# A change to a kernel

A Trainium2 kernel in Tile for eight cores. Each change is traced through the code before it is run; then its result is given, and at the end why.

## The inputs

From the reference program:

~~~python
D_MODEL = 1024
BATCH = 1
SEQ = 1024
DEPTH = 1
N_META = 16
CHUNK = 64
EPS = 1e-6
HG_HEADS = 4
HG_DIM = 128
HG_WIDTH = HG_HEADS * HG_DIM
GD_HEADS = 4
GD_DK = 128
GD_DV = 128
CONV_W = 4
N_GROUPS = 4
EXPERTS_PER_GROUP = 8
N_EXPERTS = N_GROUPS * EXPERTS_PER_GROUP
TOP_K_FINE = 2
D_FF_EXPERT = 512
MOE_BLOCK = 128
PROJ_SIZES = (HG_WIDTH, HG_WIDTH, HG_WIDTH, HG_WIDTH,
              GD_HEADS * GD_DK, GD_HEADS * GD_DK, GD_HEADS * GD_DV, GD_HEADS * GD_DV,
              GD_HEADS, GD_HEADS, D_MODEL, D_MODEL)
D_PROJ = sum(PROJ_SIZES)
kernel_name = 'hybrid_hgrn2_gdn_hmoe_block'
_drawn_inputs = setup_float32
def setup_float32(seed: int = 0) -> dict:
    key = jax.random.key(0)
    ks = jax.random.split(key, 24)
    f32 = jnp.float32
    nrm = lambda k, shape, scale: jax.random.normal(k, shape, f32) * scale
    dt = jnp.exp(jax.random.uniform(ks[7], (DEPTH, GD_HEADS), f32, math.log(1e-3), math.log(1e-1)))
    return {
        'x': nrm(ks[0], (BATCH, SEQ, D_MODEL), 1.0),
        'meta_tokens': nrm(ks[1], (N_META, D_MODEL), 1.0),
        'hg_lb_logits': nrm(ks[2], (DEPTH + 1, HG_WIDTH), 0.5),
        'norm_mix_g': 1.0 + nrm(ks[3], (DEPTH, D_MODEL), 0.01),
        'w_in': nrm(ks[4], (DEPTH, D_MODEL, D_PROJ), D_MODEL ** -0.5),
        'gd_conv_w': nrm(ks[5], (DEPTH, CONV_W, 2 * GD_HEADS * GD_DK + GD_HEADS * GD_DV), CONV_W ** -0.5),
        'gd_A_log': jnp.log(jax.random.uniform(ks[6], (DEPTH, GD_HEADS), f32, 1.0, 16.0)),
        'gd_dt_bias': dt + jnp.log(-jnp.expm1(-dt)),
        'hg_norm_g': 1.0 + nrm(ks[8], (DEPTH, HG_DIM), 0.01),
        'gd_norm_g': 1.0 + nrm(ks[9], (DEPTH, GD_DV), 0.01),
        'hg_up': nrm(ks[10], (DEPTH, HG_WIDTH, D_MODEL), HG_WIDTH ** -0.5),
        'gd_up': nrm(ks[11], (DEPTH, GD_HEADS * GD_DV, D_MODEL), (GD_HEADS * GD_DV) ** -0.5),
        'w_out': nrm(ks[12], (DEPTH, D_MODEL, D_MODEL), D_MODEL ** -0.5),
        'norm_ffn_g': 1.0 + nrm(ks[13], (DEPTH, D_MODEL), 0.01),
        'router_group_w': nrm(ks[14], (DEPTH, D_MODEL, N_GROUPS), D_MODEL ** -0.5),
        'router_group_b': nrm(ks[15], (DEPTH, N_GROUPS), 0.01),
        'router_expert_w': nrm(ks[16], (DEPTH, D_MODEL, N_EXPERTS), D_MODEL ** -0.5),
        'router_expert_b': nrm(ks[17], (DEPTH, N_EXPERTS), 0.01),
        'w_gate': nrm(ks[18], (DEPTH, N_EXPERTS, D_MODEL, D_FF_EXPERT), D_MODEL ** -0.5),
        'w_up': nrm(ks[19], (DEPTH, N_EXPERTS, D_MODEL, D_FF_EXPERT), D_MODEL ** -0.5),
        'w_down': nrm(ks[20], (DEPTH, N_EXPERTS, D_FF_EXPERT, D_MODEL), D_FF_EXPERT ** -0.5),
        'final_norm_g': 1.0 + nrm(ks[21], (D_MODEL,), 0.01),
    }
def setup_float32(seed=0):
    import zlib
    import numpy as np
    out = dict(_drawn_inputs(seed))
    spreads = {}
    factors = {'norm_mix_g': 13.736,
     'hg_norm_g': 37.228,
     'gd_norm_g': 31.992,
     'router_group_b': 64.0,
     'router_expert_b': 32.584,
     'final_norm_g': 30.106,
     'norm_ffn_g': 8.0,
     'router_group_w': 3.304,
     'router_expert_w': 3.322,
     'w_gate': 3.111,
     'w_up': 2.895,
     'w_down': 2.9}
    for name, (base, spread) in spreads.items():
        noise = np.random.default_rng([zlib.crc32(name.encode()), seed]).standard_normal(out[name].shape)
        drawn = base * np.exp(spread * noise) if base else spread * noise
        out[name] = jnp.asarray(drawn.astype(out[name].dtype))
    for name, factor in factors.items():
        out[name] = (out[name] * factor).astype(out[name].dtype)
    return out
def setup_inputs():
    return {k: jnp.asarray(v).astype(jnp.bfloat16) for k, v in setup_float32(0).items()}
~~~

## The kernel

This version passes the check below. Parts that the changes do not touch are left out, as marked.

~~~python
import numpy as np
import concourse.bass as bass
from concourse import mybir
from concourse.kernels.custom_comms.mesh import tile_mesh_allgather_device, tile_mesh_alltoall_device
AF = mybir.ActivationFunctionType
OP = mybir.AluOpType
AX = mybir.AxisListType
F32 = mybir.dt.float32
BF = mybir.dt.bfloat16
I32 = mybir.dt.int32
G8 = [list(range(8))]
EPS = 1e-6
DBG = None
FILL = 1.1
NS = 384
WIN = 160
def input_shard_spec():
    return {}
def kernel(tc, ins, outs):
    nc = tc.nc
    pid = nc.partition_id()
    V, A, PE, PL, SP = nc.vector, nc.scalar, nc.tensor, nc.gpsimd, nc.sync
    evn = [0]
    def evac(out, in_):
        evn[0] += 1
        if evn[0] % 2:
            V.tensor_copy(out, in_)
        else:
            A.copy(out, in_)
    from contextlib import ExitStack
    with ExitStack() as top:
# ... lines 32 to 35 left out
        def bank(shape, dt=F32, p=None):
            if p is None:
                bk[0] += 1
                p = bk[0] % 4
            return pps[p].tile(shape, dt, name="b")
        idf = cp.tile([128, 128], F32, name="idf")
        PL.memset(idf[:], 1.0)
        PL.affine_select(idf[:], idf[:], [[-1, 128]], OP.is_equal, 0.0, base=0, channel_multiplier=1)
        idb = cp.tile([128, 128], BF, name="idb")
        V.tensor_copy(idb[:], idf[:])
        incl = cp.tile([128, 128], F32, name="incl")
        PL.memset(incl[:], 1.0)
        PL.affine_select(incl[:], incl[:], [[1, 128]], OP.is_ge, 0.0, base=0, channel_multiplier=-1)
        sgt = cp.tile([128, 128], F32, name="sgt")
        PL.memset(sgt[:], 1.0)
        PL.affine_select(sgt[:], sgt[:], [[-1, 128]], OP.is_gt, 0.0, base=0, channel_multiplier=1)
        ones = cp.tile([128, 128], F32, name="ones")
        PL.memset(ones[:], 1.0)
        mhalf = cp.tile([128, 16], F32, name="mhalf")
        V.memset(mhalf[:], -0.5)
        lnh = cp.tile([128, 1], F32, name="lnh")
        V.memset(lnh[:], -0.6931471805599453)
        def rsqrt(dst, src, scale, eps):
            n0, n1 = src.shape
            V.tensor_scalar(dst, src, scale, eps, OP.mult, OP.add)
            PL.tensor_tensor(dst, dst, mhalf[0:n0, 0:n1], OP.pow)
        pc = top.enter_context(tc.sbuf_pool(name="pc", bufs=1))
        h2 = pc.tile([128, 1024], F32, name="h2")
        xn = [pc.tile([128, 512], BF, name=f"xn{k}") for k in range(2)]
        wf = pc.tile([128, 4, 8], F32, name="wf")
        Ms = pc.tile([128, 32], F32, name="Ms")
# ... lines 67 to 69 left out
        xa = pq.tile([128, 1024], BF, name="xa")
        oT = pq.tile([128, 8, 2, 128], BF, name="oT")
        sgm_ = pq.tile([128, 2, 2, 4, 128], F32, name="sgm_")
# ... lines 73 to 77 left out
        gmb = xs_.tile([128, 1024], BF, name="gmb")
        A.dma_start(out=gmb[:], in_=ins["norm_mix_g"][0:1, :].partition_broadcast(128))
        w_in = ins["w_in"][0].rearrange("(kb p) n -> p kb n", p=128)
        xm = xs_.tile([22, 1024], BF, name="xm")
        SP.dma_start(out=xm[0:16, :], in_=ins["meta_tokens"][:, :])
        SP.dma_start(out=xm[19:22, :], in_=ins["meta_tokens"][13:16, :])
        m0 = mx.tile([128, 2], F32, name="m0")
        hoff = ((pid + 7) % 8) * 128 + 125
        SP.dma_start(out=xm[16:19, :], in_=ins["x"][0, bass.ds(hoff, 3), :])
        SP.dma_start(out=xa[:], in_=ins["x"][0, bass.ds(pid * 128, 128), :])
        SP.dma_start(out=m0[:, 0:1], in_=m0tab[0:1, bass.ds(pid, 1)].partition_broadcast(128))
        rows = xs_.tile([64, 128], BF, name="rows")
        A.dma_start(out=rows[0:48, :], in_=ins["gd_conv_w"][0].rearrange("r (b k) -> (r b) k", k=128))
        A.dma_start(out=rows[48:56, :], in_=ins["hg_lb_logits"][:, :].rearrange("r (h k) -> (r h) k", k=128))
        A.dma_start(out=rows[56:64, :], in_=ins["norm_ffn_g"][0].rearrange("(kb k) -> kb k", k=128))
        w8 = mx.tile([128, 8, 8], BF, name="w8")
        A.dma_start(out=w8[:], in_=w_in[:, :, 4096:4104])
        ad = mx.tile([128, 2, 4], BF, name="ad")
        A.dma_start(out=ad[:, 0, :], in_=ins["gd_A_log"][0:1, :].partition_broadcast(128))
        A.dma_start(out=ad[:, 1, :], in_=ins["gd_dt_bias"][0:1, :].partition_broadcast(128))
        def wblk(off):
            t = ring.tile([128, 8, 512], BF, name="w")
            SP.dma_start(out=t[:], in_=w_in[:, :, off:off + 512])
            return t
        def ldexp(dst, src, i, e):
            SP.dma_start(out=dst[:, i], in_=ins[src][0, bass.ds(pid + 8 * e, 1)].rearrange("o (kb p) f -> p (o kb) f", p=128))
        blk = {}
        for nm, off in (("gk", 2560), ("gq", 2048), ("gv", 3072)):
            blk[nm] = wblk(off)
        gnb = mx.tile([128, 2, 128], BF, name="gnb")
        rwb = pb.tile([128, 8, 36], BF, name="rwb")
        rbias = pb.tile([128, 36], BF, name="rbias")
        gfb = pb.tile([128, 1024], BF, name="gfb")
        gfin = pb.tile([128, 1024], BF, name="gfin")
# ... lines 112 to 117 left out
        SP.dma_start(out=rwb[:, :, 0:4], in_=ins["router_group_w"][0].rearrange("(kb p) n -> p kb n", p=128))
        SP.dma_start(out=rwb[:, :, 4:36], in_=ins["router_expert_w"][0].rearrange("(kb p) n -> p kb n", p=128))
        SP.dma_start(out=rbias[:, 0:4], in_=ins["router_group_b"][0:1, :].partition_broadcast(128))
        SP.dma_start(out=rbias[:, 4:36], in_=ins["router_expert_b"][0:1, :].partition_broadcast(128))
        SP.dma_start(out=gfb[:], in_=ins["norm_ffn_g"][0:1, :].partition_broadcast(128))
        SP.dma_start(out=gfin[:], in_=ins["final_norm_g"][:].unsqueeze(0).partition_broadcast(128))
        hup = ring.tile([128, 4, 1024], BF, name="w")
        SP.dma_start(out=hup[:], in_=ins["hg_up"][0].rearrange("(h p) n -> p h n", p=128))
        gup = ring.tile([128, 4, 1024], BF, name="w")
        SP.dma_start(out=gup[:], in_=ins["gd_up"][0].rearrange("(h p) n -> p h n", p=128))
        wos = []
        for n in range(2):
            t = ring.tile([128, 8, 512], BF, name="w")
            SP.dma_start(out=t[:], in_=ins["w_out"][0].rearrange("(h p) n -> p h n", p=128)[:, :, n * 512:(n + 1) * 512])
            wos.append(t)
        xh = mx.tile([128, 8, 147], BF, name="xh")
        xl = mx.tile([128, 8, 147], BF, name="xl")
        for src, n in ((xa, 128), (xm, 22)):
            junk = xs_.tile([128, 1024], BF, name=f"junk{n}")
            s1 = xs_.tile([128, 1], F32, name=f"s1{n}")
# ... lines 138 to 142 left out
            xf = xs_.tile([128, 1024], F32, name=f"xf{n}")
# ... lines 144 to 147 left out
            hi = xs_.tile([128, 1024], BF, name=f"hi{n}")
            lo = xs_.tile([128, 1024], BF, name=f"lo{n}")
# ... lines 150 to 163 left out
            if n == 22:
                V.tensor_scalar(m0[:, 1:2], m0[:, 0:1], -1.0, 1.0, OP.mult, OP.add)
                for dst, pt in ((xh, pts[0]), (xl, pts[1])):
                    V.tensor_copy(dst[:, :, 0:16], pt[:, :, 0:16])
                    tmp = xs_.tile([128, 8, 3], BF, name="tmp")
                    V.tensor_scalar_mul(tmp[:], pt[:, :, 19:22], m0[:, 0:1])
                    V.scalar_tensor_tensor(dst[:, :, 16:19], pt[:, :, 16:19], m0[:, 1:2], tmp[:], OP.mult, OP.add)
        pt = bank([128, 64], BF, 2)
        PE.transpose(pt[:], rows[:], idb[0:64, 0:64])
        rowf = pb.tile([128, 64], F32, name="rowf")
# ... lines 174 to 177 left out
        wgs = [top.enter_context(tc.sbuf_pool(name="pg0", bufs=1, side="right")).tile([128, 2, 8, 512], BF, name="wg0")]
        for e in range(2):
            ldexp(wgs[0], "w_gate", e, e)
        rm = mx.tile([128, 4], F32, name="rm")
        PL.memset(rm[:], 1.0)
        PL.affine_select(rm[:], rm[:], [[-32, 4]], OP.is_ge, 0.0, base=0, channel_multiplier=1)
        PL.affine_select(rm[:], rm[:], [[32, 4]], OP.is_ge, 0.0, base=31, channel_multiplier=-1)
        def blockmask(dst, n):
            PL.memset(dst[:], 1.0)
            d3 = dst[:].rearrange("p (a b) -> p a b", b=n)
            PL.affine_select(d3, d3, [[-n, 128 // n], [0, n]], OP.is_ge, 0.0, base=0, channel_multiplier=1)
            PL.affine_select(d3, d3, [[n, 128 // n], [0, n]], OP.is_ge, 0.0, base=n - 1, channel_multiplier=-1)
        bms = {}
        for n in (8, 16, 32, 64):
            bms[n] = mx.tile([128, 128], BF, name=f"bm{n}")
            blockmask(bms[n], n)
        mo = []
        for n in (8, 16, 32, 64):
            d = mx.tile([128, 128], BF, name=f"mo{n}")
            PL.tensor_sub(d[:], (bms[2 * n] if n < 64 else ones)[:], bms[n][:])
            mo.append(d)
        sup = mx.tile([128, 5, 128], BF, name="sup")
        sut = pb.tile([128, 128], F32, name="sut")
# ... lines 201 to 204 left out
        sgm = mx.tile([128, 128], F32, name="sgm")
        PL.tensor_mul(sgm[:], sgt[:], bms[32][:])
        sel = mx.tile([16, 4, 2, 16], F32, name="sel")
# ... lines 208 to 225 left out
        def proj_t(pts, w):
            pt = bank([128, 512], F32, 3)
            pts.append(pt)
            n = 0
            for xx in (xh, xl):
                for kb in range(8):
                    PE.matmul(pt[:], xx[:, kb, 19:147], w[:, kb, :], start=n == 0, stop=n == 15)
                    n += 1
                    yield 512 / 1950
        def run(gen, us=1e9):
            while us > 0:
                d = next(gen, None)
                if d is None:
                    return False
                us -= d
            return True
        SG = mx.tile([128, 8, 128], F32, name="SG")
        csf = mx.tile([128, 2056], F32, name="csf")
# ... lines 244 to 246 left out
        crec = mx.tile([128, 8, 257], F32, name="crec")
        hat = mx.tile([128, 4, 128], F32, name="hat")
        gp_cm = ExitStack()
        gp = gp_cm.enter_context(tc.sbuf_pool(name="gp", bufs=1))
        def t640(nm):
            return gp.tile([128, 640], F32, name=nm)
        Y = {}
        def conv(pts, j):
# ... lines 255 to 266 left out
            y = gp.tile([128, 5, 128], F32, name=f"y{j}")
# ... lines 268 to 275 left out
        pt = bank([128, 24], F32, 2)
# ... lines 277 to 286 left out
        bm_ = gp.tile([16, 8], F32, name="bm_")
        V.tensor_copy(bm_[:], pt[0:16, 8:16])
        bga = gp.tile([128, 2, 5], F32, name="bga")
# ... lines 290 to 292 left out
        pt = bank([128, 8], F32, 2)
# ... lines 294 to 297 left out
        beta = gp.tile([128, 5], F32, name="beta")
        A.activation(beta[:], bga[:, 0, :], AF.Tanh, scale=0.5)
        V.tensor_scalar(beta[:], beta[:], 0.5, 0.5, OP.mult, OP.add)
        adf = gp.tile([128, 2, 5], F32, name="adf")
# ... lines 302 to 305 left out
        eA = gp.tile([128, 5], F32, name="eA")
        A.activation(eA[:], adf[:, 0, :], AF.Exp)
        gx = gp.tile([128, 5], F32, name="gx")
        V.tensor_add(gx[:], bga[:, 1, :], adf[:, 1, :])
        ga = gp.tile([128, 5], F32, name="ga")
# ... lines 311 to 313 left out
        gg = gp.tile([128, 5], F32, name="gg")
        V.scalar_tensor_tensor(gg[:], gx[:], 0.0, ga[:], OP.max, OP.add)
        V.scalar_tensor_tensor(gg[:], gg[:], -1.0, eA[:], OP.mult, OP.mult)
        nrm = gp.tile([128, 9], F32, name="nrm")
        rkq = mx.tile([128, 9], F32, name="rkq")
        def norm(j, n5, al):
            o = 5 * (1 - j)
            pt = bank([128, 5], F32, 2)
            sq = t640(al)[:].rearrange("p (a b) -> p a b", b=128)
            A.activation(sq[:, 0:n5], Y[j][:, 0:n5], AF.Square)
            for c in range(n5):
                PE.matmul(pt[:, c:c + 1], sq[:, c, :], ones[:, 0:1], start=True, stop=True)
            V.tensor_scalar(nrm[:, o:o + n5], pt[:, 0:n5], 4 * EPS, 1.0 if j else 128.0, OP.add, OP.mult)
            PL.tensor_tensor(rkq[:, o:o + n5], nrm[:, o:o + n5], mhalf[:, 0:n5], OP.pow)
        rk = rkq[:, 0:5]
        rinv = gp.tile([128, 5], F32, name="rinv")
        br = gp.tile([128, 5], F32, name="br")
        brr = gp.tile([128, 5], F32, name="brr")
# ... lines 332 to 340 left out
        GR = ((0, 2), (2, 4), (4, 5))
        pt = bank([128, 10], F32, 2)
# ... lines 343 to 345 left out
        ec = gp.tile([128, 10], F32, name="ec")
# ... lines 347 to 350 left out
        qT, kT = Y[0], Y[1]
        def mm(f, c0, c1, width=128, p=None):
            pt = bank([128, c1 - c0, width], F32, p)
            for c in range(c0, c1):
                f(pt[:, c - c0, :], c)
            return pt
        kt = gp.tile([128, 5, 128], F32, name="kt")
        vt = gp.tile([128, 5, 128], F32, name="vt")
        kd = gp.tile([128, 5, 128], F32, name="kd")
        bkv = gp.tile([128, 4, 128], F32, name="bkv")
        rts = gp.tile([128, 5, 128], F32, name="rts")
        qg = mx.tile([128, 4, 128], F32, name="qg")
        aT = mx.tile([128, 4, 128], F32, name="aT")
        UT = gp.tile([128, 5, 128], F32, name="UT")
        wut = mx.tile([128, 5, 2, 128], F32, name="wut")
        def bcn(t, n):
            return t[:].unsqueeze(1).to_broadcast([128, n, 128])
        def gtile(nm, c0):
            nm = {"T": "E", "X": "D", "U2": "Mx", "D4": "U1", "rti": "D2", "lo2_": "lo0_", "lo3_": "lo1_"}.get(nm, nm)
            return gp.tile([128, 2 if c0 < 4 else 1, 128], F32, name=f"{nm}{c0}")
        def gdn(c0, c1):
            nn = c1 - c0
            sl = slice(c0, c1)
            R = slice(0, nn)
            real = c0 < 4
            p = {0: 0, 2: 1, 4: 2}[c0]
            def mmg(f, width=128):
                return mm(f, c0, c1, width, p)
# ... lines 379 to 397 left out
            L = gtile("L", c0)
            A.copy(L[:, R], pt[:])
            D = gtile("D", c0)
            E = gtile("E", c0)
# ... lines 402 to 413 left out
            def offdiag(n):
                lo = gtile(f"lo{n}_", c0)
                PL.tensor_mul(lo[:, R], L[:, R], bcn(mo[n], nn))
                los.append(lo)
# ... lines 418 to 437 left out
            for n in range(nlev):
                b_ = 8 << n
                def right(ap):
                    return ap.rearrange("p (a two b) -> p a two b", two=2, b=b_)[:, :, 1, :]
                pt = mmg(lambda o, c: PE.matmul(o, los[n][:, c - c0, :], right(UT[:, c, :]), start=True, stop=True), 64)
                X = gtile("X", c0)
                V.tensor_copy(X[:, R, 0:64], pt[:])
                pt = mmg(lambda o, c: PE.transpose(o, UT[:, c, :], idf[:]))
                T = gtile("T", c0)
# ... lines 447 to 482 left out
        def meta4(t):
            return t.rearrange("p (h t) -> p h t", t=32)[:, :, 16:32]
        hk = mx.tile([128, 5, 128], F32, name="hk")
        PL.memset(hk[:, 4, :], 0.0)
        hq = mx.tile([128, 4, 128], F32, name="hq")
        lbd = gp.tile([128, 4], F32, name="lbd")
        V.tensor_sub(lbd[:], rowf[:, 52:56], rowf[:, 48:52])
        oml = gp.tile([128, 4], F32, name="oml")
        A.activation(oml[:], lbd[:], AF.Tanh, scale=0.5)
        V.tensor_scalar(oml[:], oml[:], -0.25, -0.25, OP.mult, OP.add)
        msk = gp.tile([128, 5, 128], BF, name="msk")
# ... lines 494 to 496 left out
        hb = mx.tile([128, 5, 128], F32, name="hb")
        eb = mx.tile([128, 4, 128], F32, name="eb")
        hvt = mx.tile([128, 5, 128], F32, name="hvt")
        hqe = eb
        def gate_o(nm, h0, gi):
            pts = []
            yield from proj_t(pts, blk[nm])
            pt = pts[0]
            sgt_ = mx.tile([128, 512], F32, name="sgt_")
            A.activation(sgt_[:], pt[:], AF.Tanh, scale=0.5)
            SGv = SG[:, h0:h0 + 4, :]
            V.scalar_tensor_tensor(SGv, sgt_[:].rearrange("p (a b) -> p a b", b=128), 1.0, pt[:].rearrange("p (a b) -> p a b", b=128), OP.add, OP.mult)
            PL.tensor_mul(SGv, SGv, gnb[:, gi:gi + 1, :].to_broadcast([128, 4, 128]))
        def gate_m(nm, half, br_):
            pts = []
            yield from proj_T(pts, blk[nm], 19)
            for pr in range(2):
                A.activation(sgm_[:, half, br_, 2 * pr:2 * pr + 2, :], pts[pr][:, :, 19:147], AF.Tanh, scale=0.5)
# ... lines 515 to 580 left out
            def keys(i):
                n = 16 * (i + 1)
                kf = t640("Pz0" if i % 2 else "yy0")[:, 0:512].rearrange("p (a b) -> p a b", b=128)
                kfv = kf[:, :, 0:n]
                V.tensor_tensor(kfv, hb[:, 0:4, 16 * i + 7:16 * i + 8].to_broadcast([128, 4, n]), hb[:, 0:4, 0:n], OP.subtract)
                A.activation(kfv, kfv, AF.Exp)
                (PL if i % 2 else V).tensor_mul(kfv, kfv, hk[:, 0:4, 0:n])
                return kf
# ... lines 589 to 632 left out
        for c in range(7):
            tS = mx.tile([128, 128], F32, name="tS")
# ... lines 635 to 640 left out
        wgs.append(top.enter_context(tc.sbuf_pool(name="pg1", bufs=1, side="right")).tile([128, 2, 8, 512], BF, name="wg1"))
        p3 = mx_cm.enter_context(tc.sbuf_pool(name="p3", bufs=1))
        Sin = p3.tile([128, 8, 128], F32, name="Sin")
# ... lines 644 to 653 left out
        for g in range(2):
            o4 = o4s[g]
            jk = p3.tile([128, 128], F32, name="fin_j")
            s4 = p3.tile([128, 4], F32, name=f"fin_s{g}")
# ... lines 658 to 665 left out
            on = p3.tile([128, 4, 128], F32, name=f"fin_on{g}")
# ... lines 667 to 673 left out
        if DBG:
            DBG(tc, "oT", oT[:])
            DBG(tc, "csend", csend)
            DBG(tc, "Sin", Sin[:])
        mx_cm.close()
        pf = top.enter_context(tc.sbuf_pool(name="pf", bufs=1, side="right"))
        xc = [pf.tile([128, 4, 516 - 4 * k], BF, name=f"xc{k}") for k in range(2)]
        CT = pf.tile([128, 2, 4, 128], BF, name="CT")
        sutb = pf.tile([128, 128], BF, name="sutb")
        PL.tensor_copy(sutb[:], sut[:])
        onesb = pf.tile([128, 128], BF, name="onesb")
        PL.memset(onesb[:], 1.0)
        io1 = pf.tile([128, 4, 16], F32, name="io1")
        PL.iota(io1[:], [[16, 4], [1, 16]], base=1, channel_multiplier=0, allow_small_or_imprecise_dtypes=True)
        wu = pf.tile([128, 4, 8, 512], BF, name="wu")
        wd = pf.tile([128, 4, 4, 1024], BF, name="wd")
        for dst, src in ((wu, "w_up"), (wd, "w_down")):
            for e in range(4 if dst is wu else 1):
                ldexp(dst, src, e, e)
        with tc.sbuf_pool(name="pB", bufs=1) as p2:
            mh = p2.tile([128, 8, 128], BF, name="mh")
            ml = p2.tile([128, 8, 128], BF, name="ml")
# ... lines 696 to 709 left out
            for g in range(2):
                sl = slice(g * 4, g * 4 + 4)
                mg = p2.tile([128, 4, 128], F32, name=f"mg{g}")
                t = p2.tile([128, 4, 128], F32, name=f"mt{g}")
# ... lines 714 to 718 left out
            s2 = p2.tile([128, 2], F32, name="s2")
            jk = p2.tile([128, 512], F32, name="jk")
            for nh in range(2):
                sl = slice(nh * 512, nh * 512 + 512)
                pt = bank([128, 512])
                n = 0
                for g in range(2):
                    for w in (mh, ml):
                        for kb in range(g * 4, g * 4 + 4):
                            PE.matmul(pt[:], w[:, kb, :], wos[nh][:, kb, :], start=n == 0, stop=n == 15)
                            n += 1
                V.scalar_tensor_tensor(h2[:, sl], pt[:], 0.5, xa[:, sl], OP.mult, OP.add)
                A.activation(jk[:], h2[:, sl], AF.Square, accum_out=s2[:, nh:nh + 1])
            r2 = p2.tile([128, 1], F32, name="r2")
            V.tensor_add(r2[:], s2[:, 0:1], s2[:, 1:2])
            rsqrt(r2[:], r2[:], 1.0 / 1024, EPS)
            for k in range(2):
                sl = slice(k * 512, k * 512 + 512)
                V.scalar_tensor_tensor(xn[k][:], h2[:, sl], r2[:], gfb[:, sl], OP.mult, OP.mult)
            rw = p2.tile([128, 8, 36], F32, name="rw")
            V.tensor_tensor(rw[:], rwb[:], gf.unsqueeze(2).to_broadcast([128, 8, 36]), OP.mult)
            hT = p2.tile([128, 8, 128], F32, name="hT")
            for g in range(2):
# ... lines 742 to 748 left out
            lg = p2.tile([128, 36], F32, name="lg")
# ... lines 750 to 753 left out
            gmx = p2.tile([128, 1], F32, name="gmx")
            V.reduce_max(gmx[:], lg[:, 0:4], axis=AX.X)
            gs = p2.tile([128, 4], F32, name="gs")
            V.tensor_scalar(gs[:], lg[:, 0:4], gmx[:], None, OP.subtract)
            ge = p2.tile([128, 4], F32, name="ge")
            gsum = p2.tile([128, 1], F32, name="gsum")
            A.activation(ge[:], gs[:], AF.Exp, accum_out=gsum[:])
            gadd = p2.tile([128, 4], F32, name="gadd")
            V.tensor_scalar(gadd[:], lg[:, 0:4], gmx[:], -1e30, OP.is_lt, OP.mult)
            em = p2.tile([128, 4, 8], F32, name="em")
            V.tensor_tensor(em[:], lg[:, 4:36].rearrange("p (a b) -> p a b", b=8), gadd[:].unsqueeze(2).to_broadcast([128, 4, 8]), OP.add)
            m8_ = p2.tile([128, 8], F32, name="m8_")
            V.max(m8_[:], em[:].rearrange("p a b -> p (a b)"))
            V.tensor_scalar(Ms[:], em[:].rearrange("p a b -> p (a b)"), m8_[:, 1:2], None, OP.is_ge)
            Mc = p2.tile([128, 8], F32, name="Mc")
# ... lines 769 to 771 left out
            gsel = p2.tile([128, 4], BF, name="gsel")
            V.tensor_scalar(gsel[:], lg[:, 0:4], gmx[:], None, OP.is_ge)
            pl = p2.tile([128, 8], F32, name="pl")
            V.scalar_tensor_tensor(pl[:], pt[:], 1.0, Mc[:], OP.add, OP.mult)
            C = p2.tile([128, 4, 8, 16], BF, name="C")
            for k in range(0, 4, 2):
                V.tensor_tensor(C[:, k:k + 2], io1[:, k:k + 2].unsqueeze(2).to_broadcast([128, 2, 8, 16]),
                                pl[:].unsqueeze(1).unsqueeze(3).to_broadcast([128, 2, 8, 16]), OP.is_equal)
            Cf = [C[:, k].rearrange("p c a -> p (c a)") for k in range(4)]
            for nh in range(2):
                for k in range(4):
                    pt = bank([128, 512])
                    PE.matmul(pt[:], Cf[k], xn[nh][:], start=True, stop=True)
                    evac(xc[nh][:, k, 0:512], pt[:])
                if nh == 0:
                    pt = bank([128, 4, 4])
# ... lines 788 to 790 left out
            dl = p2.tile([128, 1], F32, name="dl")
            V.tensor_sub(dl[:], m8_[:, 1:2], m8_[:, 0:1])
            e2 = p2.tile([128, 1], F32, name="e2")
            A.activation(e2[:], dl[:], AF.Exp)
            den = p2.tile([128, 1], F32, name="den")
            V.scalar_tensor_tensor(den[:], e2[:], 1.0, gsum[:], OP.add, OP.mult)
            w12 = p2.tile([128, 2], F32, name="w12")
            V.reciprocal(w12[:, 0:1], den[:])
            V.tensor_mul(w12[:, 1:2], w12[:, 0:1], e2[:])
            wb = p2.tile([128, 4, 8], F32, name="wb")
            V.tensor_scalar(wf[:], em[:], m8_[:, 0:1], w12[:, 0:1], OP.is_equal, OP.mult)
            V.tensor_scalar(wb[:], em[:], m8_[:, 1:2], w12[:, 1:2], OP.is_equal, OP.mult)
            V.tensor_add(wf[:], wf[:], wb[:])
            wt = p2.tile([128, 8], F32, name="wt")
            V.reduce_sum(wt[:], wf[:].rearrange("p g c -> p c g"), axis=AX.X)
            Cw = p2.tile([128, 4, 8, 16], BF, name="Cw")
            V.tensor_tensor(Cw[:], C[:], wt[:].unsqueeze(1).unsqueeze(3).to_broadcast([128, 4, 8, 16]), OP.mult)
            for n, c_ in enumerate((C, Cw)):
                pt = bank([128, 4, 128], BF)
                for k in range(4):
                    PE.transpose(pt[:, k, :], c_[:, k].rearrange("p c a -> p (c a)"), idb[:])
                evac(CT[:, n], pt[:])
        rq_cm.close()
        sched.__exit__(None, None, None)
        pd = top.enter_context(tc.sbuf_pool(name="pd", bufs=1))
        Rx = [pd.tile([128, 4, 516 - 4 * k], BF, name=f"Rx{k}") for k in range(2)]
        PAT = "R (S a) b c -> S (R a) b c"
        with tc.collective(replica_groups=G8, shared_outs=[Rx[0][:], Rx[1][:]], sems=2) as cc:
            for k in range(2):
                cc.remote_dma_broadcast_einops(Rx[k][:], xc[k][:], remote_sem=cc.sems[k], rearrange=PAT)
            for k in range(2):
                cc.wait_inc(cc.sems[k], 16, acquire=[Rx[k][:]])
        for e in range(1, 4):
            PL.tensor_copy(wd[0:1, e, 0, 0:1], Rx[1][0:1, 0, 0:1])
            ldexp(wd, "w_down", e, e)
        iof = pd.tile([128, NS], F32, name="iof")
        PL.iota(iof[:], [[1, NS]], base=1, channel_multiplier=0, allow_small_or_imprecise_dtypes=True)
        NB = NS // 128
        M = Rx[0][:, :, 512:516]
        pt = bank([128, 5, 4])
# ... lines 831 to 835 left out
        cs = pd.tile([128, 5, 4], F32, name="cs")
        V.tensor_copy(cs[:], pt[:])
        ex = pd.tile([128, 4], F32, name="ex")
        V.tensor_tensor_scan(ex[:], ones[:, 0:4], cs[:, 4, :], 0.0, OP.mult, OP.add)
        V.tensor_sub(ex[:], ex[:], cs[:, 4, :])
        ok = pd.tile([128, 4, 4], F32, name="ok")
        V.scalar_tensor_tensor(ok[:], cs[:, 0:4, :], float(WIN), M, OP.is_lt, OP.mult)
        slot = pd.tile([128, 4, 4], F32, name="slot")
        V.tensor_tensor(slot[:], cs[:, 0:4, :], ex[:].unsqueeze(1).to_broadcast([128, 4, 4]), OP.add)
        V.scalar_tensor_tensor(slot[:], slot[:], 1.0, ok[:], OP.add, OP.mult)
        row = pd.tile([128, 4], F32, name="row")
        V.reduce_sum(row[:], slot[:], axis=AX.X)
        okf = pd.tile([128, 4], F32, name="okf")
        okr = pd.tile([128, 4], F32, name="okr")
        y2 = [pd.tile([128, 4, 512], BF, name=f"y2{k}") for k in range(2)]
        sti = pd.tile([128, 4], I32, name="sti")
        left = pd.tile([128, 1], F32, name="left")
        nleft = pd.tile([128, 1], F32, name="nleft")
        cnt = pd.tile([128, 32], F32, name="cnt")
        nti = pd.tile([128, 1], I32, name="nti")
        with tc.sbuf_pool(name="moe", bufs=1) as mp:
            xg = mp.tile([128, 8, NS + WIN], BF, name="xg")
            PL.memset(xg[:, :, NS:], 0.0)
            Pg = mp.tile([128, 4, NS], BF, name="Pg")
            for k in range(4):
                V.tensor_scalar(Pg[:, k, :], iof[:], row[:, k:k + 1], None, OP.is_equal)
            stf = pd.tile([128, 4], F32, name="stf")
# ... lines 863 to 872 left out
            PT = mp.tile([128, NB, 4, 128], BF, name="PT")
            for b in range(NB):
                pt = bank([128, 4, 128], BF)
                for k in range(4):
                    PE.transpose(pt[:, k, :], Pg[:, k, b * 128:b * 128 + 128], idb[:])
                evac(PT[:, b], pt[:])
            okb = pd.tile([128, 4], BF, name="okb")
            V.tensor_copy(okb[:], okr[:])
            pt = bank([128, 33])
            for k in range(4):
                PE.matmul(pt[:, 32:33], CT[:, 0, k, :], okb[:, k:k + 1], start=k == 0, stop=k == 3)
            V.tensor_scalar(left[:], pt[:, 32:33], 1.5, None, OP.is_lt)
            V.tensor_scalar(nleft[:], left[:], -1.0, 1.0, OP.mult, OP.add)
            lm = pd.tile([128, 32], BF, name="lm")
            V.tensor_scalar(lm[:], Ms[:], left[:], None, OP.mult)
            PE.matmul(pt[:, 0:32], onesb[:], lm[:], start=True, stop=True)
            V.tensor_copy(cnt[:], pt[:, 0:32])
            lim = pd.tile([128, 32], F32, name="lim")
            V.tensor_scalar(lim[:], cnt[:], 0.0, None, OP.is_gt)
            ntr = pd.tile([128, 1], F32, name="ntr")
# ... lines 893 to 895 left out
            yT = [mp.tile([128, 4, NS + WIN], BF, name=f"yT{k}") for k in range(2)]
            for k in range(2):
                PL.memset(yT[k][:], 0.0)
            for e in range(4):
                if e == 0:
                    xw = xg[:, :, 0:WIN]
                else:
                    xw = mp.tile([128, 8, WIN], BF, name=f"xw{e}")
                    V.tensor_copy(xw[:], xg[:, :, bass.ds(regs[e], WIN)])
                hT_ = mp.tile([128, 4, WIN], BF, name=f"hT{e % 2}")
                for f2 in range(2):
# ... lines 907 to 913 left out
                    sg = mp.tile([128, 2, WIN], F32, name=f"sg{f2}")
# ... lines 915 to 927 left out
            y = mp.tile([128, NB, 1024], BF, name="y")
            for b in range(NB):
                pt = bank([128, 8, 128], BF)
                for d in range(8):
                    PE.transpose(pt[:, d, :], yT[d // 4][:, d % 4, b * 128:b * 128 + 128], idb[:])
                evac(y[:, b, :], pt[:].rearrange("p a b -> p (a b)"))
            for nh in range(2):
                for k in range(4):
                    pt = bank([128, 512])
                    for b in range(NB):
                        PE.matmul(pt[:], PT[:, b, k, :], y[:, b, nh * 512:(nh + 1) * 512], start=b == 0, stop=b == NB - 1)
                    evac(y2[nh][:, k, :], pt[:])
        rio = pd.tile([128, 32], F32, name="rio")
        PL.iota(rio[:], [[-1, 32]], base=64, channel_multiplier=0, allow_small_or_imprecise_dtypes=True)
        prc = [pd.tile([128, 4, 512], BF, name=f"prc{k}") for k in range(2)]
        with tc.collective(replica_groups=G8, shared_outs=[prc[0][:], prc[1][:]], sems=2) as cc:
            for k in range(2):
                cc.remote_dma_broadcast_einops(prc[k][:], y2[k][:], remote_sem=cc.sems[k], rearrange=PAT)
            for k in range(2):
                cc.wait_inc(cc.sems[k], 16, acquire=[prc[k][:]])
        with tc.sbuf_pool(name="more", bufs=1) as mp:
            nt = nc.values_load(nti[0:1, 0:1], min_val=0, max_val=32)
            with tc.For_i(0, nt, 1):
                key = mp.tile([128, 32], F32, name="key")
                V.scalar_tensor_tensor(key[:], cnt[:], 0.0, rio[:], OP.is_gt, OP.mult)
                kmx = mp.tile([128, 1], F32, name="kmx")
                V.reduce_max(kmx[:], key[:], axis=AX.X)
                sel = mp.tile([128, 32], F32, name="sel")
                V.tensor_scalar(sel[:], key[:], kmx[:], None, OP.is_equal)
                V.tensor_scalar(key[:], key[:], kmx[:], None, OP.is_lt)
                V.tensor_mul(cnt[:], cnt[:], key[:])
                V.tensor_mul(sel[:], sel[:], wf[:].rearrange("p g c -> p (g c)"))
                wl = mp.tile([128, 1], F32, name="wl")
                V.reduce_sum(wl[:], sel[:], axis=AX.X)
                V.tensor_mul(wl[:], wl[:], left[:])
                efi = mp.tile([128, 1], I32, name="efi")
                V.tensor_scalar(efi[:], kmx[:], -1.0, 64.0, OP.mult, OP.add)
                er = nc.values_load(efi[0:1, 0:1], engines=(mybir.EngineType.SP,), min_val=0, max_val=31)
                wx = [mp.tile([128, 8, 512], BF, name=f"wx{n}") for n in range(3)]
# ... lines 967 to 970 left out
                xT = mp.tile([128, 8, 128], BF, name="xT")
# ... lines 972 to 975 left out
                hT_ = mp.tile([128, 4, 128], BF, name="hT")
# ... lines 977 to 982 left out
                sg = mp.tile([128, 4, 128], F32, name="sg")
                A.activation(sg[:], pg[:], AF.Silu)
                V.tensor_mul(hT_[:], pu[:], sg[:])
                for nh in range(2):
                    sl = slice(nh * 512, nh * 512 + 512)
                    pt = bank([128, 512])
                    for f in range(4):
                        PE.matmul(pt[:], hT_[:, f, :], wdx[:, f, sl], start=f == 0, stop=f == 3)
                    V.scalar_tensor_tensor(h2[:, sl], pt[:], wl[:], h2[:, sl], OP.mult, OP.add)
        with tc.sbuf_pool(name="fin", bufs=1) as fp:
            s3 = fp.tile([128, 2], F32, name="s3")
            jk = fp.tile([128, 512], F32, name="jk3")
            for nh in range(2):
                sl = slice(nh * 512, nh * 512 + 512)
                pt = bank([128, 512])
                for k in range(4):
                    PE.matmul(pt[:], CT[:, 1, k, :], prc[nh][:, k, :], start=k == 0, stop=k == 3)
                V.scalar_tensor_tensor(h2[:, sl], pt[:], nleft[:], h2[:, sl], OP.mult, OP.add)
                A.activation(jk[:], h2[:, sl], AF.Square, accum_out=s3[:, nh:nh + 1])
            r3 = fp.tile([128, 1], F32, name="r3")
            V.tensor_add(r3[:], s3[:, 0:1], s3[:, 1:2])
            rsqrt(r3[:], r3[:], 1.0 / 1024, EPS)
            outv = outs[0][0].rearrange("(r p) f -> p r f", p=128)
            for k in range(2):
                sl = slice(k * 512, k * 512 + 512)
                of = fp.tile([128, 512], BF, name=f"of{k}")
                V.scalar_tensor_tensor(of[:], h2[:, sl], r3[:], gfin[:, sl], OP.mult, OP.mult)
                oall = fp.tile([128, 8, 512], BF, name=f"oall{k}")
                tile_mesh_allgather_device(tc, oall[:], of[:], "R p f -> S p R f", replica_groups=G8)
                SP.dma_start(out=outv[:, :, sl], in_=oall[:])
~~~

## The check

Each version is built for the chip and then run in the instruction-level simulator with its race detector on. The run must end, and the outputs must be finite and agree with the reference within bounds. A version can fail by a data race, a semaphore race, a deadlock, NaN or inf, wrong values, a read of memory that it has not written, or a refusal by the build. The simulator fills memory that was never written with NaN and refuses most reads of bytes that still belong to an earlier tile. Tile gives a tile its slot at its first write; tiles of one tag take their slots in the order in which the code first writes them, while other ready work may be reordered; a deadlock over slots is found when the kernel is built.

## Change 1, to the kernel above

~~~diff
--- before.py
+++ after.py
@@ -1,6 +1,8 @@
 import numpy as np
 import concourse.bass as bass
 from concourse import mybir
+from concourse.libnrt import PhysicalAddress, get_dma_mask_from_physical, logical_to_physical_core_id
+from concourse.kernels.custom_comms.operand import DstId, remote_transfer
 from concourse.kernels.custom_comms.mesh import tile_mesh_allgather_device, tile_mesh_alltoall_device
 AF = mybir.ActivationFunctionType
 OP = mybir.AluOpType
@@ -13,7 +15,7 @@
 DBG = None
 FILL = 1.1
 NS = 384
-WIN = 160
+WIN = 128
 def input_shard_spec():
     return {}
 def kernel(tc, ins, outs):
@@ -678,6 +680,7 @@
         mx_cm.close()
         pf = top.enter_context(tc.sbuf_pool(name="pf", bufs=1, side="right"))
         xc = [pf.tile([128, 4, 516 - 4 * k], BF, name=f"xc{k}") for k in range(2)]
+        C = pf.tile([128, 4, 8, 16], BF, name="C")
         CT = pf.tile([128, 2, 4, 128], BF, name="CT")
         sutb = pf.tile([128, 128], BF, name="sutb")
         PL.tensor_copy(sutb[:], sut[:])
@@ -718,6 +721,7 @@
                 V.tensor_sub(ml[:, sl], mg[:], mh[:, sl])
             s2 = p2.tile([128, 2], F32, name="s2")
             jk = p2.tile([128, 512], F32, name="jk")
+            hgf = p2.tile([128, 1024], F32, name="hgf")
             for nh in range(2):
                 sl = slice(nh * 512, nh * 512 + 512)
                 pt = bank([128, 512])
@@ -728,13 +732,14 @@
                             PE.matmul(pt[:], w[:, kb, :], wos[nh][:, kb, :], start=n == 0, stop=n == 15)
                             n += 1
                 V.scalar_tensor_tensor(h2[:, sl], pt[:], 0.5, xa[:, sl], OP.mult, OP.add)
+                PL.tensor_mul(hgf[:, sl], h2[:, sl], gfb[:, sl])
                 A.activation(jk[:], h2[:, sl], AF.Square, accum_out=s2[:, nh:nh + 1])
             r2 = p2.tile([128, 1], F32, name="r2")
             V.tensor_add(r2[:], s2[:, 0:1], s2[:, 1:2])
             rsqrt(r2[:], r2[:], 1.0 / 1024, EPS)
             for k in range(2):
                 sl = slice(k * 512, k * 512 + 512)
-                V.scalar_tensor_tensor(xn[k][:], h2[:, sl], r2[:], gfb[:, sl], OP.mult, OP.mult)
+                PL.tensor_scalar(xn[k][:], hgf[:, sl], r2[:], None, OP.mult)
             rw = p2.tile([128, 8, 36], F32, name="rw")
             V.tensor_tensor(rw[:], rwb[:], gf.unsqueeze(2).to_broadcast([128, 8, 36]), OP.mult)
             hT = p2.tile([128, 8, 128], F32, name="hT")
@@ -773,14 +778,12 @@
             V.tensor_scalar(gsel[:], lg[:, 0:4], gmx[:], None, OP.is_ge)
             pl = p2.tile([128, 8], F32, name="pl")
             V.scalar_tensor_tensor(pl[:], pt[:], 1.0, Mc[:], OP.add, OP.mult)
-            C = p2.tile([128, 4, 8, 16], BF, name="C")
-            for k in range(0, 4, 2):
-                V.tensor_tensor(C[:, k:k + 2], io1[:, k:k + 2].unsqueeze(2).to_broadcast([128, 2, 8, 16]),
-                                pl[:].unsqueeze(1).unsqueeze(3).to_broadcast([128, 2, 8, 16]), OP.is_equal)
+            for k in range(4):
+                V.tensor_tensor(C[:, k], io1[:, k].unsqueeze(1).to_broadcast([128, 8, 16]), pl[:].unsqueeze(2).to_broadcast([128, 8, 16]), OP.is_equal)
             Cf = [C[:, k].rearrange("p c a -> p (c a)") for k in range(4)]
             for nh in range(2):
                 for k in range(4):
-                    pt = bank([128, 512])
+                    pt = bank([128, 512], BF)
                     PE.matmul(pt[:], Cf[k], xn[nh][:], start=True, stop=True)
                     evac(xc[nh][:, k, 0:512], pt[:])
                 if nh == 0:
@@ -801,15 +804,6 @@
             V.tensor_scalar(wf[:], em[:], m8_[:, 0:1], w12[:, 0:1], OP.is_equal, OP.mult)
             V.tensor_scalar(wb[:], em[:], m8_[:, 1:2], w12[:, 1:2], OP.is_equal, OP.mult)
             V.tensor_add(wf[:], wf[:], wb[:])
-            wt = p2.tile([128, 8], F32, name="wt")
-            V.reduce_sum(wt[:], wf[:].rearrange("p g c -> p c g"), axis=AX.X)
-            Cw = p2.tile([128, 4, 8, 16], BF, name="Cw")
-            V.tensor_tensor(Cw[:], C[:], wt[:].unsqueeze(1).unsqueeze(3).to_broadcast([128, 4, 8, 16]), OP.mult)
-            for n, c_ in enumerate((C, Cw)):
-                pt = bank([128, 4, 128], BF)
-                for k in range(4):
-                    PE.transpose(pt[:, k, :], c_[:, k].rearrange("p c a -> p (c a)"), idb[:])
-                evac(CT[:, n], pt[:])
         rq_cm.close()
         sched.__exit__(None, None, None)
         pd = top.enter_context(tc.sbuf_pool(name="pd", bufs=1))
@@ -847,12 +841,14 @@
         V.reduce_sum(row[:], slot[:], axis=AX.X)
         okf = pd.tile([128, 4], F32, name="okf")
         okr = pd.tile([128, 4], F32, name="okr")
-        y2 = [pd.tile([128, 4, 512], BF, name=f"y2{k}") for k in range(2)]
+        CW = ((0, 512), (512, 256), (768, 256))
+        y2 = [pd.tile([128, 4, w], BF, name=f"y2{k}") for k, (o, w) in enumerate(CW)]
         sti = pd.tile([128, 4], I32, name="sti")
         left = pd.tile([128, 1], F32, name="left")
         nleft = pd.tile([128, 1], F32, name="nleft")
         cnt = pd.tile([128, 32], F32, name="cnt")
         nti = pd.tile([128, 1], I32, name="nti")
+        oall = [pd.tile([128, 8, 512], BF, name=f"oall{k}") for k in range(2)]
         with tc.sbuf_pool(name="moe", bufs=1) as mp:
             xg = mp.tile([128, 8, NS + WIN], BF, name="xg")
             PL.memset(xg[:, :, NS:], 0.0)
@@ -876,6 +872,15 @@
                 for k in range(4):
                     PE.transpose(pt[:, k, :], Pg[:, k, b * 128:b * 128 + 128], idb[:])
                 evac(PT[:, b], pt[:])
+            wt = mp.tile([128, 8], F32, name="wt")
+            V.reduce_sum(wt[:], wf[:].rearrange("p g c -> p c g"), axis=AX.X)
+            Cw = mp.tile([128, 4, 8, 16], BF, name="Cw")
+            V.tensor_tensor(Cw[:], C[:], wt[:].unsqueeze(1).unsqueeze(3).to_broadcast([128, 4, 8, 16]), OP.mult)
+            for n, c_ in enumerate((C, Cw)):
+                pt = bank([128, 4, 128], BF)
+                for k in range(4):
+                    PE.transpose(pt[:, k, :], c_[:, k].rearrange("p c a -> p (c a)"), idb[:])
+                evac(CT[:, n], pt[:])
             okb = pd.tile([128, 4], BF, name="okb")
             V.tensor_copy(okb[:], okr[:])
             pt = bank([128, 33])
@@ -896,6 +901,8 @@
             yT = [mp.tile([128, 4, NS + WIN], BF, name=f"yT{k}") for k in range(2)]
             for k in range(2):
                 PL.memset(yT[k][:], 0.0)
+            for k in range(2):
+                PL.memset(oall[k][:], 0.0)
             for e in range(4):
                 if e == 0:
                     xw = xg[:, :, 0:WIN]
@@ -931,19 +938,21 @@
                 for d in range(8):
                     PE.transpose(pt[:, d, :], yT[d // 4][:, d % 4, b * 128:b * 128 + 128], idb[:])
                 evac(y[:, b, :], pt[:].rearrange("p a b -> p (a b)"))
-            for nh in range(2):
-                for k in range(4):
-                    pt = bank([128, 512])
-                    for b in range(NB):
-                        PE.matmul(pt[:], PT[:, b, k, :], y[:, b, nh * 512:(nh + 1) * 512], start=b == 0, stop=b == NB - 1)
-                    evac(y2[nh][:, k, :], pt[:])
+            for n, (o, w) in enumerate(CW):
+                for k0 in range(0, 4, 512 // w):
+                    nk = 512 // w
+                    pt = bank([128, nk, w])
+                    for k in range(nk):
+                        for b in range(NB):
+                            PE.matmul(pt[:, k, :], PT[:, b, k0 + k, :], y[:, b, o:o + w], start=b == 0, stop=b == NB - 1)
+                    evac(y2[n][:, k0:k0 + nk, :], pt[:])
         rio = pd.tile([128, 32], F32, name="rio")
         PL.iota(rio[:], [[-1, 32]], base=64, channel_multiplier=0, allow_small_or_imprecise_dtypes=True)
-        prc = [pd.tile([128, 4, 512], BF, name=f"prc{k}") for k in range(2)]
-        with tc.collective(replica_groups=G8, shared_outs=[prc[0][:], prc[1][:]], sems=2) as cc:
-            for k in range(2):
+        prc = [pd.tile([128, 4, w], BF, name=f"prc{k}") for k, (o, w) in enumerate(CW)]
+        with tc.collective(replica_groups=G8, shared_outs=[p_[:] for p_ in prc], sems=3) as cc:
+            for k in range(3):
                 cc.remote_dma_broadcast_einops(prc[k][:], y2[k][:], remote_sem=cc.sems[k], rearrange=PAT)
-            for k in range(2):
+            for k in range(3):
                 cc.wait_inc(cc.sems[k], 16, acquire=[prc[k][:]])
         with tc.sbuf_pool(name="more", bufs=1) as mp:
             nt = nc.values_load(nti[0:1, 0:1], min_val=0, max_val=32)
@@ -990,23 +999,42 @@
                         PE.matmul(pt[:], hT_[:, f, :], wdx[:, f, sl], start=f == 0, stop=f == 3)
                     V.scalar_tensor_tensor(h2[:, sl], pt[:], wl[:], h2[:, sl], OP.mult, OP.add)
         with tc.sbuf_pool(name="fin", bufs=1) as fp:
-            s3 = fp.tile([128, 2], F32, name="s3")
+            cf_cm = ExitStack()
+            cf = cf_cm.enter_context(tc.collective(replica_groups=G8, shared_outs=[oall[0][:], oall[1][:]], sems=2))
+            s3 = fp.tile([128, 3], F32, name="s3")
+            hg_ = fp.tile([128, 1024], F32, name="hg_")
             jk = fp.tile([128, 512], F32, name="jk3")
-            for nh in range(2):
-                sl = slice(nh * 512, nh * 512 + 512)
-                pt = bank([128, 512])
+            for n, (o, w) in enumerate(CW):
+                sl = slice(o, o + w)
+                pt = bank([128, w])
                 for k in range(4):
-                    PE.matmul(pt[:], CT[:, 1, k, :], prc[nh][:, k, :], start=k == 0, stop=k == 3)
+                    PE.matmul(pt[:], CT[:, 1, k, :], prc[n][:, k, :], start=k == 0, stop=k == 3)
                 V.scalar_tensor_tensor(h2[:, sl], pt[:], nleft[:], h2[:, sl], OP.mult, OP.add)
-                A.activation(jk[:], h2[:, sl], AF.Square, accum_out=s3[:, nh:nh + 1])
+                A.activation(jk[:, 0:w], h2[:, sl], AF.Square, accum_out=s3[:, n:n + 1])
+                V.tensor_mul(hg_[:, sl], h2[:, sl], gfin[:, sl])
             r3 = fp.tile([128, 1], F32, name="r3")
-            V.tensor_add(r3[:], s3[:, 0:1], s3[:, 1:2])
+            V.reduce_sum(r3[:], s3[:], axis=AX.X)
             rsqrt(r3[:], r3[:], 1.0 / 1024, EPS)
             outv = outs[0][0].rearrange("(r p) f -> p r f", p=128)
+            of = [fp.tile([128, 512], BF, name=f"of{k}") for k in range(2)]
             for k in range(2):
                 sl = slice(k * 512, k * 512 + 512)
-                of = fp.tile([128, 512], BF, name=f"of{k}")
-                V.scalar_tensor_tensor(of[:], h2[:, sl], r3[:], gfin[:, sl], OP.mult, OP.mult)
-                oall = fp.tile([128, 8, 512], BF, name=f"oall{k}")
-                tile_mesh_allgather_device(tc, oall[:], of[:], "R p f -> S p R f", replica_groups=G8)
-                SP.dma_start(out=outv[:, :, sl], in_=oall[:])
+                if k == 0:
+                    V.tensor_scalar(of[k][:], hg_[:, sl], r3[:], None, OP.mult)
+                else:
+                    A.activation(of[k][:], hg_[:, sl], AF.Copy, scale=r3[:])
+            got = 0
+            for arm in tc.SwitchCoreId([mybir.EngineType.Pool]):
+                rank = arm.logical % 8
+                home = logical_to_physical_core_id(arm.logical - rank, arm.node_id_4, trn_type="TRN2")
+                to = PhysicalAddress.from_phys(home, node_id=arm.node_id_4)
+                masks = [get_dma_mask_from_physical(logical_to_physical_core_id(arm.logical - rank + r, arm.node_id_4, trn_type="TRN2"), home) for r in range(8)]
+                for k in range(2):
+                    cf.remote_dma_fused([remote_transfer(dst_ids=[DstId(rid=to.rid, pnc=to.pnc)], dma_engine_mask=masks[rank],
+                                                         remote_sem=cf.sems[k].sem, src=of[k][:], dst=oall[k][:, rank, :])])
+                if rank == 0:
+                    for k in range(2):
+                        cf.wait_inc(cf.sems[k], sum(m.bit_count() for m in masks), acquire=[oall[k][:]])
+            cf_cm.close()
+            for k in range(2):
+                SP.dma_start(out=outv[:, :, k * 512:k * 512 + 512], in_=oall[k][:])
~~~

### Trace

1. Hunks in order.
 - Imports; `WIN` 160→128, which sets `xg`, `yT`, `xw`, `hT_`, `sg` shapes and the `ok` threshold.
 - `C` moves from `p2` to `pf`, 4·8·16·2 = 1024 B.
 - New `hgf` in `p2`, 4096 B, written by GpSimd; `xn` now comes from `hgf` and `r2`.
 - `C` is built in four pieces.
 - The gather tile becomes `bank([128, 512], BF)`, a matmul output.
 - `wt`, `Cw` and the `CT` transposes move into the `moe` pool.
 - `CW` splits 1024 columns as 512/256/256; `y2`, `prc`, semaphores and the final loop follow it.
 - `oall` moves to `pd` and is zeroed on GpSimd.
 - The final allgather becomes per-core sends to rank 0 under collective `cf`.

2. `WIN`. With 128, `xg` is [128, 8, 512] and `xg[:, :, NS:]` is columns 384..511, zeroed. `xw = xg[:, :, 0:WIN]` is 128 wide. For `e` = 1..3 the slice is `bass.ds(regs[e], WIN)`; a start up to 384 ends at 512, the tile's end. The bounds on `regs` lie in left-out lines. Are tokens at position 128 or later lost? `ok` tests `cs < float(WIN)`, so they get slot 0; `left` is built from `okb`, and `nt` drives the extra-expert loop. The visible path gives them to the loop, and `nleft` masks them out of the main sum.

3. `hgf`. For `nh` = 0, `PL.tensor_mul(hgf[:, 0:512], h2, gfb)` reads SBUF only; `nh` = 1 fills 512..1023. Then `PL.tensor_scalar(xn[k][:], hgf[:, sl], r2[:], None, OP.mult)` reads both halves after they are written. `r2` comes from `PL.tensor_tensor` with `pow` inside `rsqrt`, also on GpSimd. The Trainium skill (GPSIMD Engine Reference) warns that successive Pool instructions do not order different cores, but here each partition reads only its own partition's value, and Tile tracks the tiles. No PSUM operand is involved, so this holds.

4. `C`. For `k` = 0, `io1[:, 0]` is [128, 16] broadcast to [128, 8, 16], and `pl` [128, 8] likewise; the output `C[:, 0]` is [128, 8, 16]. `k` = 3 has the same shape. Values match the old two-piece form. `C` in `pf` is first written here and read by `Cf` and later by `Cw`, so it outlives `pB`.

5. Gather matmul: `pt = bank([128, 512], BF)` followed by `PE.matmul(pt[:], Cf[k], xn[nh][:], start=True, stop=True)`. First trip `nh` = 0, `k` = 0; middle `nh` = 0, `k` = 3; last `nh` = 1, `k` = 3: eight plain matmuls with a bf16 PSUM output of 1024 B. Could it be a transpose, for which a 2-byte output is allowed? No: `PE.matmul` is called with stationary `Cf[k]` and moving `xn[nh]`, not `PE.transpose`, and no transpose argument is given. Numerically a one-hot selection loses nothing in bf16, so values are not the issue. Legality is: the Trainium skill (PSUM — Partial Sum Buffer) states that TensorE's output on trn2 is fp32, except that transposes write the input dtype; bf16 matmul output is a later chip's ability. No printed line of the earlier code has this form: its bf16 banks carry `PE.transpose`. Whether a left-out line relaxes a builder check is not visible, but the operand breaks the stated rule on every schedule. This remains open as a finding.

6. `CT`. `wt` reads `wf`, complete after `V.tensor_add(wf[:], ...)`. `Cw` reads `C` and `wt`. For `n` = 0 and 1, four transposes of [128, 128] fill a bf16 bank of 1024 B, then `evac(CT[:, n], pt[:])`. The first `CT` read printed after this is `PE.matmul(pt[:, 32:33], CT[:, 0, k, :], ...)`, placed later. `CT[:, 1]` is read only in the final loop. Writers come first under the same name.

7. `CW` loops. `n` = 0: `w` = 512, `nk` = 1, `k0` = 0,1,2,3, bank [128, 1, 512]. `n` = 1: `w` = 256, `nk` = 2, `k0` = 0,2, bank [128, 2, 256] = 2048 B. Does the second group's `start` damage the first? Group `k` = 0 runs `b` = 0..2 to its stop before `k` = 1 starts; clearing bits leaves data alone, and the first group adds nothing afterwards. `n` = 2 covers 768..1023. Widths sum to 1024. `y2[n][:, k0:k0 + nk, :]` matches the bank's shape.

8. The second broadcast has three semaphores, `shared_outs` of three tiles and three waits of 16; one semaphore per tile, so increments do not mix.

9. Final loop. `s3` is [128, 3] with columns 0, 1, 2 written by the three activations, then `V.reduce_sum` over all three. `hg_` receives 512 + 256 + 256 columns before `of` reads either half. `A.activation(of[1], hg_, AF.Copy, scale=r3[:])` takes a [128, 1] scale, which ScalarE allows.

10. `cf`. Each rank sends `of[k]` to `oall[k][:, rank, :]` on rank 0: eight disjoint rows per `k`. Rank 0 waits for the sum of all mask bits; the old broadcast waits for 16 from eight senders, consistent with two engines each if each mask has two bits. Separate `cf.sems[k]` keep the halves apart. Is `oall`'s zeroing ordered against remote writes? It precedes the collective entry, which names both tiles in `shared_outs`. Ranks 1..7 write zeros to their own `outs`; the memset makes those reads defined. Whether those copies are compared is not printed, so only a possible value fault remains.

11. Space in bytes during `moe`. Right side: `wg0` and `wg1` 32768, `pf` 65536 + 8224 + 1024 + 2048 + 768 = 77600, total 110368. Left, printed tiles: `cp` about 2500, `pc` 6400, `pb` 5512, `pd` about 44000 with `oall` 16384, `moe` about 40000. The sum is about 208800 against about 212,800. Left-out tiles prevent a true total; the printed ones fit.

12. Weighing. Reordered `CT`, split `CW`, `hgf` and the semaphore counts close. The gather to rank 0 and the tight space stay uncertain. The bf16 output of an ordinary matmul is certain on every schedule and would be met at build, before any run. The forecast is a refusal by the build, with the reservation that the builder's exact check is unseen.

Verdict before the run: the build refuses it (chance of passing: 42 in 100).

### Result

The version was refused by the build.

~~~text
   AssertionError: matmul output must be fp32 out.dtype=bfloat16
~~~

## Trying a fix

Step 5 of the trace already found this fault: the message's out.dtype=bfloat16 belongs to the output of PE.matmul(pt[:], Cf[k], xn[nh][:], ...), whose bank([128, 512], BF) the change introduced. A repair has to give that tile fp32 again; the other printed BF banks hold only transposes.

~~~diff
--- before.py
+++ after.py
@@ -784,5 +784,5 @@
             for nh in range(2):
                 for k in range(4):
-                    pt = bank([128, 512], BF)
+                    pt = bank([128, 512])
                     PE.matmul(pt[:], Cf[k], xn[nh][:], start=True, stop=True)
                     evac(xc[nh][:, k, 0:512], pt[:])
~~~

The gather bank is fp32 again, 512 columns or 2048 bytes, exactly one PSUM bank, and evac narrows to the bf16 xc as before the change. No SBUF space is added. Risks that the first fault may have hidden: the SBUF total near 208800 of about 212,800 bytes with left-out tiles, the sends to rank 0 and their count from the masks, and ranks 1 to 7 writing zeros to their outputs. These leave the outcome moderately likely to pass. Chance of passing: 66 in 100.

The patched version passed the check.

The run confirms that the fp32 bank clears the refusal and that the patched version, which was not run on a chip, builds and passes whole. It does not prove the sends to rank 0, their mask count or the zeros of ranks 1 to 7 one by one. The patch cures the fault that the message reports. It gives up only the change's bf16 gather bank and adds no ordering. The check asks for no other repair.

## Why change 1 failed

The Trainium skill's PSUM page decides the case: on trn2 TensorE writes fp32, except that transposes write the input dtype uncast. Before the change `bank` took its default `dt=F32` for the gather, and `evac(xc[nh][:, k, 0:512], pt[:])` made the conversion to bf16 after the matmul. The patched version returns to that order.

On a chip. The build refuses this version, so no program exists and nothing reaches a chip.

The trace in hindsight. Step 5 decided it: it separated an ordinary matmul from a transpose and applied the PSUM page's output rule.

Step 2 (the bounds of `regs`), step 10 (two bits per mask, and whether the copies of ranks 1 to 7 are compared) and step 11 (unprinted tiles) rested on left-out lines or a guess, and each said so.

The refusal settled none of those doubts. The patched version keeps the gather to rank 0, the split `CW` and every tile's SBUF size, and it passed. The space therefore suffices, and none of the other doubts was a fault that the check reports. The run does not give the values of `regs` or the bits of a mask.

To carry over. When a change alters the dtype of a PSUM tile, check which TensorE instruction writes it: on trn2 a plain matmul needs an fp32 output, and only a transpose may write another dtype, which is that of its input.
